# A change to a kernel

A Trainium2 kernel in raw Bass for eight cores. Each change is traced through the code before it is run; then its result is given, and at the end why.

## The inputs

From the reference program:

~~~python
D_MODEL = 1024
BATCH = 16
SEQ = 4096
DEPTH = 1
GRID_W = 64
CTX_LEN = 256
POOL_WIDTH = 512
POOL_WINDOWS = (2, 4, 8, 16)
POOL_GROUPS = len(POOL_WINDOWS)
POOL_GC = POOL_WIDTH // POOL_GROUPS
N_HEADS = 16
N_KV_HEADS = 4
GROUP = N_HEADS // N_KV_HEADS
HEAD_DIM = 64
ATTN_WIDTH = N_HEADS * HEAD_DIM
KV_WIDTH = N_KV_HEADS * HEAD_DIM
WINDOW = 128
Q_BLOCK = 128
ROPE_BASE = 10000.0
ROPE_AXIS_DIM = HEAD_DIM // 2
EPS = 1e-6
NEG_INF = -1e30
SPLITS = (POOL_WIDTH, POOL_WIDTH, ATTN_WIDTH, KV_WIDTH, KV_WIDTH, ATTN_WIDTH, 2 * D_MODEL)
IN_WIDTH = POOL_WIDTH * 2 + ATTN_WIDTH * 2 + KV_WIDTH * 2 + 2 * D_MODEL
K_OFF = 2 * POOL_WIDTH + ATTN_WIDTH
V_OFF = K_OFF + KV_WIDTH
kernel_name = "hybrid_pool_window_gqa_dit_block"
def setup_inputs(seed: int = 0) -> dict:
    key = jax.random.key(seed)
    ks = jax.random.split(key, 16)
    f32 = jnp.float32
    nrm = lambda k, shp, s: jax.random.normal(k, shp, f32) * s
    return {
        "x": nrm(ks[0], (BATCH, SEQ, D_MODEL), 1.0),
        "c": nrm(ks[1], (BATCH, D_MODEL), 1.0),
        "ctx": nrm(ks[2], (BATCH, CTX_LEN, D_MODEL), 1.0),
        "c_ctx": nrm(ks[3], (D_MODEL,), 1.0),
        "w_mod": nrm(ks[4], (DEPTH, D_MODEL, 3 * D_MODEL), 0.5 * D_MODEL ** -0.5),
        "b_mod": nrm(ks[5], (DEPTH, 3 * D_MODEL), 0.02),
        "norm_pre_g": 1.0 + nrm(ks[6], (DEPTH, D_MODEL), 0.05),
        "norm_post_g": 1.0 + nrm(ks[7], (DEPTH, D_MODEL), 0.05),
        "w_in": nrm(ks[8], (DEPTH, D_MODEL, IN_WIDTH), D_MODEL ** -0.5),
        "pool_w": nrm(ks[9], (DEPTH, POOL_GROUPS, POOL_GC, POOL_GC), POOL_GC ** -0.5),
        "pool_scale": 0.5 + nrm(ks[10], (DEPTH, POOL_WIDTH), 0.1),
        "sink": nrm(ks[11], (DEPTH, N_HEADS), 0.5),
        "w_branch_a": nrm(ks[12], (DEPTH, POOL_WIDTH, D_MODEL), POOL_WIDTH ** -0.5),
        "w_branch_b": nrm(ks[13], (DEPTH, ATTN_WIDTH, D_MODEL), ATTN_WIDTH ** -0.5),
        "w_out": nrm(ks[14], (DEPTH, D_MODEL, D_MODEL), D_MODEL ** -0.5),
    }
~~~

## The kernel

This version passes the check below. Parts that the changes do not touch are left out, as marked.

~~~python
import numpy as np
from contextlib import ExitStack
import concourse.bass as bass
import concourse.mybir as mybir
from concourse.ap import AP
from concourse.bass_utils import run_bass_kernel_spmd
F32 = mybir.dt.float32
BF16 = mybir.dt.bfloat16
AF = mybir.ActivationFunctionType
ALU = mybir.AluOpType
D = 1024
NCORES = 8
BPC = 2
CTX = 256
EPS = 1e-6
HP = [0, 4, 1, 5, 2, 6, 3, 7, 8, 12, 9, 13, 10, 14, 11, 15]
POOL_WINDOWS = (2, 4, 8, 16)
ENGINES = ("pe", "act", "dve", "pool", "sp")
class Buf:
    __slots__ = ("name", "last_w", "readers", "excl", "touch")
    def __init__(self, name, excl=False):
        self.name = name
        self.last_w = None
        self.readers = []
        self.touch = 0
        self.excl = excl
class Tracker:
    def __init__(self):
        self.ops = {e: [] for e in ENGINES}
        self.count = {}
        self.known = {e: {} for e in ENGINES}
        self.snap = {}
        self.opn = 0
    def _need(self, eng, ev, waits):
        if ev is None:
            return
        key, val = ev
        if eng == "pe" and key == "pe":
            return
        if self.known[eng].get(key, 0) >= val:
            return
        if val > self.count.get(key, 0):
            raise RuntimeError(f"pending event {ev} needed by {eng}")
        waits[key] = max(waits.get(key, 0), val)
    def _apply_waits(self, eng, waits):
        kn = self.known[eng]
        for key, val in waits.items():
            if kn.get(key, 0) < val:
                kn[key] = val
            sn = self.snap.get((key, val))
            if sn:
                for k2, v2 in sn.items():
                    if kn.get(k2, 0) < v2:
                        kn[k2] = v2
    def emit(self, eng, fn, reads=(), writes=(), inc=True, dma_sem=None):
        waits = {}
        self.opn += 1
# ... lines 58 to 86 left out
        for b in writes:
            b.last_w = ev
            b.readers = []
        self.ops[eng].append((sorted(waits.items()), fn, incspec))
        return ev
    def barrier(self):
        allv = dict(self.count)
        for eng in ENGINES:
            waits = {}
            for key, val in allv.items():
                if val > 0 and self.known[eng].get(key, 0) < val:
                    if eng == "pe" and key == "pe":
                        continue
                    waits[key] = val
            self._apply_waits(eng, waits)
            if waits:
                self.ops[eng].append((sorted(waits.items()), None, None))
    def final_wait(self, eng, keys):
        waits = {k: self.count[k] for k in keys if self.count.get(k, 0) > 0}
        self._apply_waits(eng, waits)
        self.ops[eng].append((sorted(waits.items()), None, None))
    def replay_engine(self, eng, eobj, sems):
        for waits, fn, incspec in self.ops[eng]:
            for key, val in waits:
                eobj.wait_ge(sems[key], val)
            if fn is None:
                continue
            ins = fn(eobj)
            if incspec is not None:
                ins.then_inc(sems[incspec[0]], incspec[1])
# ... lines 117 to 146 left out
def build_program(L, STOP=0):
    NT = L // 128
    nc = bass.Bass("TRN2", target_bir_lowering=False)
    def din(name, shape):
        return nc.dram_tensor(name, list(shape), F32, kind="ExternalInput").ap()
# ... lines 152 to 169 left out
    y_d = nc.dram_tensor("y", [BPC, L, D], F32, kind="ExternalOutput").ap()
    ggs_d = nc.dram_tensor("gg_scr", [BPC, D], F32, kind="ExternalOutput").ap()
    tr = Tracker()
    E = tr.emit
    es = ExitStack()
    semkeys = list(ENGINES)
    def pstep(t):
        return t[:].ap[0][0]
    def view(t, off, dims):
        a = t[:]
        return AP(a.tensor, a.offset + off, [[a.ap[0][0], 128]] + [list(d) for d in dims])
    def pview(t, p0, pn, off, dims):
        a = t[p0:p0 + pn]
        return AP(a.tensor, a.offset + off, [[a.ap[0][0], pn]] + [list(d) for d in dims])
    with es:
        def sb(name, shape, dt, stack=es):
            return stack.enter_context(nc.sbuf_tensor("s_" + name, list(shape), dt))
        Wtok = sb("Wtok", [128, 8, 3072], BF16)
        Wfeat = sb("Wfeat", [128, 8, 2560], BF16)
        Wa = sb("Wa", [128, 4, D], BF16)
        Wb = sb("Wb", [128, 8, D], BF16)
        Wo = sb("Wo", [128, 8, D], BF16)
        Wp = sb("Wp", [128, 4, 128], BF16)
        ident = sb("ident", [128, 128], BF16)
        band = sb("band", [128, 640], BF16)
        mh = sb("mh", [128, 1], F32)
        gs = sb("gs", [128, 32], F32)
        sh = sb("sh", [128, 32], F32)
        gg = sb("gg", [128, D], F32)
        esink = sb("esink", [128, 16], F32)
        kTc = sb("kTc", [128, 2, CTX], BF16)
        vc = sb("vc", [128, 2, 4, 66], BF16)
        NPB = 7
        pball = es.enter_context(nc.psum_tensor("pball", [128, NPB * 512], F32))
        tbank = es.enter_context(nc.psum_tensor("tbank", [128, 1024], BF16))
        pbuf = [Buf(f"pb{i}", excl=True) for i in range(NPB)]
        tbuf = Buf("tbank", excl=True)
        busy = set()
        def claim(js):
            tr.opn += 1
            for j in js:
                pbuf[j].touch = tr.opn
        def next_bank():
            j = min((q for q in range(NPB) if q not in busy), key=lambda q: pbuf[q].touch)
            claim([j])
            return pball[:, j * 512:(j + 1) * 512], pbuf[j]
        def next_pair():
            j = min((q for q in range(NPB - 1) if not busy & {q, q + 1}), key=lambda q: max(pbuf[q].touch, pbuf[q + 1].touch))
            claim([j, j + 1])
            return j, [pbuf[j], pbuf[j + 1]]
        def hold_pair():
            j, bufs = next_pair()
            busy.update((j, j + 1))
            return j, bufs
        def release(j):
            busy.difference_update((j, j + 1))
        def pbv(j, off, dims):
            return view(pball, j * 512 + off, dims)
        B = {}
        def bf(name):
            if name not in B:
                B[name] = Buf(name)
            return B[name]
        dma_sems = []
        def dsem(name):
            if name not in dma_sems:
                dma_sems.append(name)
            return name
        E("pool", lambda e: e.memset(mh[:], -0.5), writes=[bf("mh")])
        def ld(dst_ap, src_ap, bname):
            s_ = dsem("d_" + bname)
            E("sp", lambda e: e.dma_start(out=dst_ap, in_=src_ap), writes=[bf(bname)], dma_sem=s_)
        with ExitStack() as ps_:
            identf = sb("identf", [128, 128], F32, ps_)
            NS = 5
            stg = [sb(f"stg{i}", [128, 1536], F32, ps_) for i in range(NS)]
            pscl = sb("pscl", [128, 512], F32, ps_)
            sinkb = sb("sinkb", [128, 16], F32, ps_)
            E("pool", lambda e: e.memset(identf[:], 0.0), writes=[bf("identf")])
            E("pool", lambda e: e.affine_select(out=identf[:], in_=identf[:], pattern=[[-1, 128]],
                                                compare_op=ALU.not_equal, fill=1.0, base=0, channel_multiplier=1),
              reads=[bf("identf")], writes=[bf("identf")])
            E("pool", lambda e: e.tensor_copy(out=ident[:], in_=identf[:]), reads=[bf("identf")], writes=[bf("ident")])
            ld(pscl[:], pscale_d.partition_broadcast(128), "pscl")
            ld(sinkb[:], sink_d.partition_broadcast(128), "sinkb")
            cast_rr = {"i": 0, "s": 0}
            def load_cast(dst_ap, src_ap, n, dst_buf, mul_ap=None):
                si = cast_rr["s"] % NS
                cast_rr["s"] += 1
                sbuf_ = bf(f"stg{si}")
                s_ = dsem(f"d_stg{si}")
                E("sp", lambda e: e.dma_start(out=stg[si][:, 0:n], in_=src_ap), writes=[sbuf_], dma_sem=s_)
                if mul_ap is not None:
                    E("dve", lambda e: e.tensor_tensor(out=dst_ap, in0=stg[si][:, 0:n], in1=mul_ap, op=ALU.mult),
                      reads=[sbuf_, bf("pscl")], writes=[dst_buf])
# ... lines 265 to 302 left out
            def load_wmod(blk):
                wi = blk % 2
                E("sp", lambda e: e.dma_start(
                    out=wst[wi][:], in_=wmod_d[:, blk * 512:(blk + 1) * 512].rearrange("(k p) n -> p k n", p=128)),
                  writes=[bf(f"wst{wi}")], dma_sem=dsem(f"d_wst{wi}"))
# ... lines 308 to 362 left out
        NX = 3
        NR = 3
        NPT = 6
        xs_ = [sb(f"xt{i}", [128, D], F32) for i in range(NX)]
        ropet = [sb(f"ropet{i}", [128, 128], F32) for i in range(NX)]
        xsb = sb("xsb", [128, D], BF16)
        hT = [sb(f"hT{i}", [128, 8, 128], BF16) for i in range(3)]
        qrot = sb("qrot", [128, D], BF16)
        yb = sb("yb", [128, D], BF16)
        krot = sb("krot", [128, 256], BF16)
        rt1 = sb("rt1", [128, 512], F32)
        rt2 = sb("rt2", [128, 512], F32)
        qT = sb("qT", [128, 8, 128], BF16)
        kT = [sb(f"kT{i}", [128, 2, 128], BF16) for i in range(NR)]
        Vr = [sb(f"Vr{i}", [128, 4, 66], BF16) for i in range(NR)]
        xa = [sb(f"xa{i}", [128, 512], BF16) for i in range(NR)]
        ttmp = sb("ttmp", [128, 512], BF16)
        Gb = sb("Gb", [128, D], BF16)
        Gbr = sb("Gbr", [128, 512], F32)
        Ga = sb("Ga", [128, 512], BF16)
        Tm = sb("Tm", [128, 2, 512], BF16)
        PT = [sb(f"PT{i}", [128, 2, 512], BF16) for i in range(NPT)]
        pooled = sb("pooled", [128, 512], BF16)
        ybT = sb("ybT", [128, 8, 128], BF16)
        mgT = sb("mgT", [128, 8, 128], BF16)
        mu = [sb(f"mu{i}", [128, 512], F32) for i in range(2)]
        mv = sb("mv", [128, 512], F32)
        small = sb("small", [128, 64], F32)
        for i in range(NR):
            E("pool", lambda e, i=i: e.memset(Vr[i][:, :, 64:66], 1.0), writes=[bf(f"Vr{i}")])
        E("pool", lambda e: e.memset(vc[:, :, :, 64:66], 1.0), writes=[bf("vc")])
        c_eps1 = float(D * EPS)
        c_eps2 = float(D * 16.0 * EPS)
# ... lines 396 to 401 left out
        NW = len(work)
        def issue_load(k):
            if k >= NW:
                return
            kind, b, i = work[k]
            slot = k % NX
            src = ctx_d if kind == "ctx" else x_d
            E("sp", lambda e: e.dma_start(out=xs_[slot][:], in_=src[b, i * 128:(i + 1) * 128, :]),
              writes=[bf(f"xt{slot}")], dma_sem=dsem(f"d_x{slot}"))
            if kind == "lat":
                E("sp", lambda e: e.dma_start(out=ropet[slot][:], in_=rope_d[i]), writes=[bf(f"ropet{slot}")],
                  dma_sem=dsem(f"d_rope{slot}"))
        def norm_stat(k):
            if k >= NW:
                return
            xt = xs_[k % NX]
            xb = bf(f"xt{k % NX}")
            E("act", lambda e: e.activation(out=xsb[:], in_=xt[:], func=AF.Square, accum_out=small[:, 0:1]),
              reads=[xb], writes=[bf("xsb"), bf("ss")])
            E("dve", lambda e: e.tensor_scalar_add(out=small[:, 1:2], in0=small[:, 0:1], scalar1=c_eps1), reads=[bf("ss")], writes=[bf("ssb")])
            E("pool", lambda e: e.tensor_tensor(out=small[:, 2:3], in0=small[:, 1:2], in1=mh[:], op=ALU.pow),
              reads=[bf("ssb"), bf("mh")], writes=[bf("rstd")])
        def norm_scale(k):
            if k >= NW:
                return
            xt = xs_[k % NX]
            E("act", lambda e: e.activation(out=xsb[:], in_=xt[:], func=AF.Copy, scale=small[:, 2:3]),
              reads=[bf(f"xt{k % NX}"), bf("rstd")], writes=[bf("xsb")])
        def norm_T(k):
            if k >= NW:
                return
            h3 = k % 3
            j = 2 if work[k][0] == "ctx" else work[k][1]
            for c in range(8):
                E("pe", lambda e, c=c: e.transpose(out=tbank[:, c * 128:(c + 1) * 128], in_=xsb[:, c * 128:(c + 1) * 128], identity=ident[:]),
                  reads=[bf("xsb"), bf("ident")], writes=[tbuf], inc=(c == 7))
            for c in range(8):
                E("dve", lambda e, c=c: e.tensor_scalar(out=hT[h3][:, c, :], in0=tbank[:, c * 128:(c + 1) * 128],
                                                        scalar1=gs[:, c * 4 + j:c * 4 + j + 1], scalar2=sh[:, c * 4 + j:c * 4 + j + 1],
                                                        op0=ALU.mult, op1=ALU.add),
                  reads=[tbuf, bf("gs"), bf("sh")], writes=[bf(f"hT{h3}_{c}")])
        def proj_tok(k, nb):
            pb, pbb = next_bank()
            h3 = k % 3
            for c in range(8):
                E("pe", lambda e, c=c: e.matmul(out=pb, lhsT=hT[h3][:, c, :], rhs=Wtok[:, c, nb * 512:(nb + 1) * 512],
                                                start=(c == 0), stop=(c == 7)),
                  reads=[bf(f"hT{h3}_{c}"), bf("Wtok")], writes=[pbb], inc=(c == 7))
            return pb, pbb
        def rope(pb, pbb, nheads, rslot, out_t, out_off, out_buf):
            n = nheads * 64
            rb = bf(f"ropet{rslot}")
            cc = view(ropet[rslot], 0, [[0, nheads], [1, 64]])
            po = pb.offset
            E("dve", lambda e: e.tensor_tensor(out=view(rt1, 0, [[64, nheads], [1, 64]]), in0=AP(pb.tensor, po, [pb.ap[0], [64, nheads], [1, 64]]), in1=cc, op=ALU.mult),
              reads=[pbb, rb], writes=[bf("rt1")])
            for a in range(2):
                E("dve", lambda e, a=a: e.tensor_tensor(out=view(rt2, 32 * a, [[64, nheads], [16, 2], [1, 16]]),
                                                        in0=AP(pb.tensor, po + 32 * a + 16, [pb.ap[0], [64, nheads], [-16, 2], [1, 16]]),
                                                        in1=view(ropet[rslot], 64 + 32 * a, [[0, nheads], [16, 2], [1, 16]]), op=ALU.mult),
                  reads=[pbb, rb], writes=[bf(f"rt2_{a}")])
            E("pool", lambda e: e.tensor_tensor(out=out_t[:, out_off:out_off + n], in0=rt1[:, 0:n], in1=rt2[:, 0:n], op=ALU.add),
              reads=[bf("rt1"), bf("rt2_0"), bf("rt2_1")], writes=[out_buf])
        def v_copy(pb, pbb, dst, dbuf):
            E("act", lambda e: e.activation(out=dst, in_=AP(pb.tensor, pb.offset + 256, [pb.ap[0], [64, 4], [1, 64]]), func=AF.Copy),
              reads=[pbb], writes=[dbuf])
        def do_kv(k):
            ring = k % NR
            pb, pbb = proj_tok(k, 2)
            rope(pb, pbb, 4, k % NX, krot, 0, bf("krot"))
            v_copy(pb, pbb, Vr[ring][:, :, 0:64], bf(f"Vr{ring}"))
        def do_kT(k):
            ring = k % NR
            for c in range(2):
                E("pe", lambda e, c=c: e.transpose(out=tbank[:, c * 128:(c + 1) * 128], in_=krot[:, c * 128:(c + 1) * 128], identity=ident[:]),
                  reads=[bf("krot"), bf("ident")], writes=[tbuf], inc=(c == 1))
            E("dve", lambda e: e.tensor_copy(out=view(kT[ring], 0, [[1, 256]]), in_=tbank[:, 0:256]), reads=[tbuf], writes=[bf(f"kT{ring}")])
        def do_xa(k):
            ring = k % NR
            pb, pbb = proj_tok(k, 3)
            E("act", lambda e: e.activation(out=xa[ring][:], in_=pb, func=AF.Copy), reads=[pbb], writes=[bf(f"xa{ring}")])
        def do_q(k, nb):
            pb, pbb = proj_tok(k, nb)
            rope(pb, pbb, 8, k % NX, qrot, nb * 512, bf(f"qrot{nb}"))
        def do_qT(k):
            for c in range(8):
                E("pe", lambda e, c=c: e.transpose(out=tbank[:, c * 128:(c + 1) * 128], in_=qrot[:, c * 128:(c + 1) * 128], identity=ident[:]),
                  reads=[bf(f"qrot{c // 4}"), bf("ident")], writes=[tbuf], inc=(c == 7))
            E("dve", lambda e: e.tensor_copy(out=view(qT, 0, [[1, 1024]]), in_=tbank[:, :]), reads=[tbuf], writes=[bf("qT")])
        def stage_ctx(k):
            t = work[k][2]
            pb, pbb = proj_tok(k, 2)
            E("act", lambda e: e.activation(out=krot[:], in_=AP(pb.tensor, pb.offset, [pb.ap[0], [1, 256]]), func=AF.Copy), reads=[pbb], writes=[bf("krot")])
            v_copy(pb, pbb, vc[:, t, :, 0:64], bf("vc"))
            for c in range(2):
                E("pe", lambda e, c=c: e.transpose(out=tbank[:, c * 128:(c + 1) * 128], in_=krot[:, c * 128:(c + 1) * 128], identity=ident[:]),
                  reads=[bf("krot"), bf("ident")], writes=[tbuf], inc=(c == 1))
            E("dve", lambda e: e.tensor_copy(out=kTc[:, :, t * 128:(t + 1) * 128], in_=view(tbank, 0, [[128, 2], [1, 128]])),
              reads=[tbuf], writes=[bf("kTc")])
        pt_next = [0]
        late_out = []
        def attend(k):
            _, b, i = work[k]
            ring, rprev, rnext = k % NR, (k - 1) % NR, (k + 1) % NR
            slot = k % NX
            h3 = k % 3
            nk = k + 1 if i < NT - 1 else None
            blocks = {"self": (kT[ring], bf(f"kT{ring}"), 0, 128, Vr[ring], bf(f"Vr{ring}"), 0, None)}
            if i > 0:
                blocks["prev"] = (kT[rprev], bf(f"kT{rprev}"), 0, 128, Vr[rprev], bf(f"Vr{rprev}"), 0, 1)
            if i < NT - 1:
                blocks["next"] = (kT[rnext], bf(f"kT{rnext}"), 0, 128, Vr[rnext], bf(f"Vr{rnext}"), 0, -1)
            for t in range(2):
                blocks[f"c{t}"] = (kTc, bf("kTc"), t * 128, CTX, vc, bf("vc"), t * 264, None)
            held = {0: {}, 1: {}}
            def qk(p, name):
                if name not in blocks:
                    return
                kt, kb, koff, kpitch, _, _, _, tri = blocks[name]
                j, bufs = next_pair()
                for par in range(2):
                    rhs_q = pview(qT, 64 * par, 64, p * 512, [[128, 4], [1, 128]])
                    lk = pview(kt, 64 * par, 64, p * kpitch + koff, [[1, 128]])
                    E("pe", lambda e, par=par, rhs_q=rhs_q, lk=lk: e.matmul(out=pbv(j, par * 512, [[1, 512]]), lhsT=lk, rhs=rhs_q, start=True, stop=True),
                      reads=[kb, bf("qT")], writes=[bufs[par]])
                s = pt_next[0] % NPT
                pt_next[0] += 1
                held[p][name] = s
                E("act", lambda e: e.activation(out=view(PT[s], 0, [[1, 1024]]), in_=pbv(j, 0, [[1, 1024]]), func=AF.Exp, scale=0.125),
                  reads=bufs, writes=[bf(f"PT{s}")])
                if tri is not None:
                    E("pool", lambda e: e.affine_select(out=view(PT[s], 0, [[128, 8], [1, 128]]), in_=view(PT[s], 0, [[128, 8], [1, 128]]),
                                                        pattern=[[0, 8], [-tri, 128]], compare_op=ALU.is_ge, fill=0.0, base=0,
                                                        channel_multiplier=tri),
                      reads=[bf(f"PT{s}")], writes=[bf(f"PT{s}")])
            def pv(p):
                j, bufs = hold_pair()
                names = list(held[p])
                for par in range(2):
                    for r in range(4):
                        for ti, name in enumerate(names):
                            _, _, _, _, vt, vb, voff, _ = blocks[name]
                            s = held[p][name]
                            last = ti == len(names) - 1
                            E("pe", lambda e, par=par, r=r, ti=ti, s=s, vt=vt, voff=voff, last=last: e.matmul(
                                out=pbv(j, par * 512 + r * 128, [[1, 65]]), lhsT=PT[s][:, par, r * 128:(r + 1) * 128],
                                rhs=view(vt, voff + (2 * p + par) * 66, [[1, 65]]), start=(ti == 0), stop=last),
                              reads=[bf(f"PT{s}"), vb], writes=[bufs[par]], inc=(r == 3 and last))
                d0 = 8 + 16 * p
                den = view(small, d0, [[4, 2], [1, 4]])
                E("dve", lambda e: e.tensor_tensor(out=den, in0=pbv(j, 64, [[512, 2], [128, 4]]),
                                                   in1=view(esink, 8 * p, [[1, 2], [2, 4]]), op=ALU.add),
                  reads=bufs + [bf("esink")], writes=[bf(f"den{p}")])
                E("dve", lambda e: e.reciprocal(out=small[:, d0 + 8:d0 + 16], in_=small[:, d0:d0 + 8]), reads=[bf(f"den{p}")], writes=[bf(f"rec{p}")])
                E("pool", lambda e: e.tensor_tensor(out=view(Gbr, 0, [[256, 2], [64, 4], [1, 64]]), in0=view(Gb, p * 512, [[64, 2], [128, 4], [1, 64]]),
                                                    in1=view(small, d0 + 8, [[4, 2], [1, 4], [0, 64]]), op=ALU.mult),
                  reads=[bf("Gb0"), bf("Gb1"), bf(f"rec{p}")], writes=[bf("Gbr")])
                def fin():
                    release(j)
                    E("dve", lambda e: e.tensor_tensor(out=view(yb, p * 512, [[64, 2], [128, 4], [1, 64]]), in0=pbv(j, 0, [[512, 2], [128, 4], [1, 64]]),
                                                       in1=view(Gbr, 0, [[256, 2], [64, 4], [1, 64]]), op=ALU.mult),
                      reads=bufs + [bf("Gbr")], writes=[bf(f"yb{p}")])
                return fin
            def feat_group(ch0):
                pb, pbb = next_bank()
                for c4 in range(4):
                    ch = ch0 + c4
                    for c in range(8):
                        E("pe", lambda e, c4=c4, ch=ch, c=c: e.matmul(
                            out=pb[:, c4 * 128:(c4 + 1) * 128], lhsT=Wfeat[:, c, ch * 128:(ch + 1) * 128], rhs=hT[h3][:, c, :],
                            start=(c == 0), stop=(c == 7)),
                          reads=[bf(f"hT{h3}_{c}"), bf("Wfeat")], writes=[pbb], inc=(c == 7 and c4 == 3))
                return pb, pbb
            def silu_gate(pb, pbb, dst, dbuf):
                E("act", lambda e: e.activation(out=ttmp[:], in_=pb, func=AF.Tanh, scale=0.5), reads=[pbb], writes=[bf("ttmp")])
                E("dve", lambda e: e.scalar_tensor_tensor(out=dst, in0=ttmp[:], scalar=1.0, in1=pb, op0=ALU.add, op1=ALU.mult),
                  reads=[bf("ttmp"), pbb], writes=[dbuf])
            def do_gb(nb):
                pb, pbb = proj_tok(k, 4 + nb)
                silu_gate(pb, pbb, Gb[:, nb * 512:(nb + 1) * 512], bf(f"Gb{nb}"))
            def do_ga():
                pb, pbb = feat_group(0)
                silu_gate(pb, pbb, Ga[:], bf("Ga"))
            def do_gm(half, rd):
                pb, pbb = feat_group(4 + half * 8 + rd * 4)
                E("act", lambda e: e.activation(out=Tm[:, half, :], in_=pb, func=AF.Tanh, scale=0.5), reads=[pbb], writes=[bf(f"Tm{half}")])
            def do_pool1():
                pb, pbb = next_bank()
                for g in range(4):
                    def mm(rs, c0, c1, boff, start, stop, g=g):
                        E("pe", lambda e: e.matmul(out=pb[:, g * 128 + c0:g * 128 + c1], lhsT=xa[rs][:, g * 128:(g + 1) * 128],
                                                   rhs=band[:, boff:boff + c1 - c0], start=start, stop=stop),
                          reads=[bf(f"xa{rs}"), bf("band")], writes=[pbb], inc=(g == 3 and rs == (rnext if i < NT - 1 else rprev)))
                    mid, edge = g * 128, 512 + g * 32
                    if i == 0:
                        mm(ring, 0, 8, edge, True, True)
                        mm(ring, 8, 128, mid + 8, True, False)
                    elif i == NT - 1:
                        mm(ring, 120, 128, edge + 8, True, True)
                        mm(ring, 0, 120, mid, True, False)
                    else:
                        mm(ring, 0, 128, mid, True, False)
                    if i > 0:
                        mm(rprev, 0, 8, edge + 16, False, i == NT - 1)
                    if i < NT - 1:
                        mm(rnext, 120, 128, edge + 24, False, True)
                E("dve", lambda e: e.tensor_copy(out=pooled[:], in_=pb), reads=[pbb], writes=[bf("pooled")])
            def do_pool2():
                pb, pbb = next_bank()
                for g in range(4):
                    E("pe", lambda e, g=g: e.matmul(out=pb[:, g * 128:(g + 1) * 128], lhsT=Wp[:, g, :], rhs=pooled[:, g * 128:(g + 1) * 128],
                                                    start=True, stop=True),
                      reads=[bf("pooled"), bf("Wp")], writes=[pbb], inc=(g == 3))
                E("dve", lambda e: e.tensor_tensor(out=pooled[:], in0=pb, in1=Ga[:], op=ALU.mult),
                  reads=[pbb, bf("Ga")], writes=[bf("pooled")])
            def do_A(rd):
                pa, pab = next_bank()
                for c4 in range(4):
                    cd = rd * 4 + c4
                    for c in range(4):
                        E("pe", lambda e, c4=c4, cd=cd, c=c: e.matmul(out=pa[:, c4 * 128:(c4 + 1) * 128], lhsT=Wa[:, c, cd * 128:(cd + 1) * 128],
                                                                     rhs=pooled[:, c * 128:(c + 1) * 128], start=(c == 0), stop=(c == 3)),
                          reads=[bf("pooled"), bf("Wa")], writes=[pab], inc=(c == 3 and c4 == 3))
                E("dve", lambda e: e.scalar_tensor_tensor(out=mu[rd][:], in0=Tm[:, 0, :], scalar=1.0, in1=pa, op0=ALU.add, op1=ALU.mult),
                  reads=[bf("Tm0"), pab], writes=[bf(f"mu{rd}")])
            def do_B(rd):
                pbk, pbkb = next_bank()
                for c4 in range(4):
                    cd = rd * 4 + c4
                    for c in range(8):
                        E("pe", lambda e, c4=c4, cd=cd, c=c: e.matmul(out=pbk[:, c4 * 128:(c4 + 1) * 128], lhsT=Wb[:, c, cd * 128:(cd + 1) * 128],
                                                                     rhs=ybT[:, c, :], start=(c == 0), stop=(c == 7)),
                          reads=[bf(f"ybT{c // 4}"), bf("Wb")], writes=[pbkb], inc=(c == 7 and c4 == 3))
                E("dve", lambda e: e.scalar_tensor_tensor(out=mv[:], in0=Tm[:, 1, :], scalar=1.0, in1=pbk, op0=ALU.add, op1=ALU.mult),
                  reads=[bf("Tm1"), pbkb], writes=[bf("mv")])
                E("pool", lambda e: e.tensor_tensor(out=view(mgT, rd * 512, [[1, 512]]), in0=mu[rd][:], in1=mv[:], op=ALU.add),
                  reads=[bf(f"mu{rd}"), bf("mv")], writes=[bf(f"mgT{rd}")])
            def do_ybT():
                for c in range(8):
                    E("pe", lambda e, c=c: e.transpose(out=tbank[:, c * 128:(c + 1) * 128], in_=yb[:, c * 128:(c + 1) * 128], identity=ident[:]),
                      reads=[bf(f"yb{c // 4}"), bf("ident")], writes=[tbuf], inc=(c == 7))
                for hh in range(2):
                    E("dve", lambda e, hh=hh: e.tensor_copy(out=view(ybT, hh * 512, [[1, 512]]), in_=tbank[:, hh * 512:(hh + 1) * 512]),
                      reads=[tbuf], writes=[bf(f"ybT{hh}")])
            def do_out():
                j, bufs = hold_pair()
                for kh in range(2):
                    for nb in range(2):
                        for c in range(4 * kh, 4 * kh + 4):
                            E("pe", lambda e, nb=nb, c=c: e.matmul(out=pbv(j, nb * 512, [[1, 512]]), lhsT=mgT[:, c, :], rhs=Wo[:, c, nb * 512:(nb + 1) * 512],
                                                                   start=(c == 0), stop=(c == 7)),
                              reads=[bf(f"mgT{c // 4}"), bf("Wo")], writes=[bufs[nb]], inc=(c == 7))
                E("act", lambda e: e.activation(out=xsb[:], in_=pbv(j, 0, [[1, 1024]]), func=AF.Square, accum_out=small[:, 3:4]),
                  reads=bufs, writes=[bf("xsb"), bf("ss2")])
                E("dve", lambda e: e.tensor_scalar_add(out=small[:, 5:6], in0=small[:, 3:4], scalar1=c_eps2), reads=[bf("ss2")], writes=[bf("ss2s")])
                E("pool", lambda e: e.tensor_tensor(out=small[:, 6:7], in0=small[:, 5:6], in1=mh[:], op=ALU.pow),
                  reads=[bf("ss2s"), bf("mh")], writes=[bf("r2")])
                def fin():
                    release(j)
                    for nb in range(2):
                        sc_, scb = (mv, bf("mv")) if nb else (Gbr, bf("Gbr"))
                        E("dve", lambda e, nb=nb, sc_=sc_: e.scalar_tensor_tensor(out=sc_[:], in0=pbv(j, nb * 512, [[1, 512]]), scalar=small[:, 6:7],
                                                                                 in1=gg[:, nb * 512:(nb + 1) * 512], op0=ALU.mult, op1=ALU.mult),
                          reads=[bufs[nb], bf("r2"), bf("gg")], writes=[scb])
                        E("pool", lambda e, nb=nb, sc_=sc_: e.tensor_tensor(out=xs_[slot][:, nb * 512:(nb + 1) * 512], in0=xs_[slot][:, nb * 512:(nb + 1) * 512],
                                                                           in1=sc_[:], op=ALU.add),
                          reads=[scb, bf(f"xt{slot}")], writes=[bf(f"xt{slot}")])
                    E("sp", lambda e: e.dma_start(out=y_d[b, i * 128:(i + 1) * 128, :], in_=xs_[slot][:]), reads=[bf(f"xt{slot}")],
                      writes=[bf(f"xt{slot}")], dma_sem=dsem(f"d_y{slot}"))
                return fin
            qk(0, "self")
            if nk is not None:
                do_kv(nk)
            qk(0, "prev")
            fin = late_out.pop()() if late_out else None
            qk(0, "c0")
            if nk is not None:
                do_kT(nk)
                do_q(nk, 0)
            if fin is not None:
                fin()
            issue_load(k + 2)
            qk(0, "next")
            if nk is not None:
                do_q(nk, 1)
            qk(0, "c1")
            if nk is not None:
                do_xa(nk)
            qk(1, "self")
            do_gb(0)
            fin0 = pv(0)
            qk(1, "prev")
            do_gb(1)
            do_pool1()
            qk(1, "next")
            fin0()
            do_ga()
            qk(1, "c0")
            do_gm(0, 0)
            qk(1, "c1")
            do_pool2()
            if nk is not None:
                do_qT(nk)
            norm_stat(k + 2)
            do_gm(1, 0)
            fin1 = pv(1)
            do_A(0)
            do_gm(0, 1)
            norm_scale(k + 2)
            fin1()
            do_ybT()
            do_A(1)
            do_B(0)
            norm_T(k + 2)
            do_gm(1, 1)
            do_B(1)
            late_out.append(do_out)
            if nk is None:
                late_out.pop()()()
        def fetch(k):
            issue_load(k)
            norm_stat(k)
            norm_scale(k)
            norm_T(k)
        issue_load(1)
        fetch(0)
        norm_stat(1)
        norm_scale(1)
        norm_T(1)
        for k in range(NW):
            kind, b, i = work[k]
            if kind == "ctx":
                if i == 0:
                    E("sp", lambda e, b=b: e.dma_start(out=gg[:], in_=ggs_d[b:b + 1, :].partition_broadcast(128)),
                      reads=[bf("ggs")], writes=[bf("gg")], dma_sem=dsem("d_gg"))
                stage_ctx(k)
                fetch(k + 2)
                continue
            if i == 0:
                do_kv(k)
                do_q(k, 0)
                do_q(k, 1)
                do_kT(k)
                do_xa(k)
                do_qT(k)
            attend(k)
        tr.final_wait("sp", [k for k in dma_sems if k.startswith("d_y")])
        print("sbuf remaining", nc.sbuf_bytes_remaining, {e: len(tr.ops[e]) for e in ENGINES})
        sems = {}
        for k in list(ENGINES) + dma_sems:
            sems[k] = es.enter_context(nc.semaphore(k))
        with nc.Block() as block:
            @block.sync
            def _(e):
                tr.replay_engine("sp", e, sems)
            @block.scalar
            def _(e):
                tr.replay_engine("act", e, sems)
            @block.vector
            def _(e):
                tr.replay_engine("dve", e, sems)
            @block.gpsimd
            def _(e):
                tr.replay_engine("pool", e, sems)
            @block.tensor
            def _(e):
                tr.replay_engine("pe", e, sems)
# ... lines 769 to 802 left out
_PROGRAMS = {}
# ... lines 804 to 809 left out
    Bn, L, _ = x.shape
# ... lines 811 to 831 left out
def kernel(**inputs):
    return kernel_impl(**inputs)
~~~

## The check

Each version is built for the chip and then run in the instruction-level simulator with its race detector on. The run must end, and the outputs must be finite and agree with the reference within bounds. A version can fail by a data race, a semaphore race, a deadlock, NaN or inf, wrong values, a read of memory that it has not written, or a refusal by the build. The simulator fills memory that was never written with NaN and refuses most reads of bytes that still belong to an earlier tile.

## Change 1, to the kernel above

~~~diff
--- before.py
+++ after.py
@@ -190,7 +190,6 @@
         Wb = sb("Wb", [128, 8, D], BF16)
         Wo = sb("Wo", [128, 8, D], BF16)
         Wp = sb("Wp", [128, 4, 128], BF16)
-        ident = sb("ident", [128, 128], BF16)
         band = sb("band", [128, 640], BF16)
         mh = sb("mh", [128, 1], F32)
         gs = sb("gs", [128, 32], F32)
@@ -199,11 +198,9 @@
         esink = sb("esink", [128, 16], F32)
         kTc = sb("kTc", [128, 2, CTX], BF16)
         vc = sb("vc", [128, 2, 4, 66], BF16)
-        NPB = 7
+        NPB = 8
         pball = es.enter_context(nc.psum_tensor("pball", [128, NPB * 512], F32))
-        tbank = es.enter_context(nc.psum_tensor("tbank", [128, 1024], BF16))
         pbuf = [Buf(f"pb{i}", excl=True) for i in range(NPB)]
-        tbuf = Buf("tbank", excl=True)
         busy = set()
         def claim(js):
             tr.opn += 1
@@ -240,16 +237,10 @@
             s_ = dsem("d_" + bname)
             E("sp", lambda e: e.dma_start(out=dst_ap, in_=src_ap), writes=[bf(bname)], dma_sem=s_)
         with ExitStack() as ps_:
-            identf = sb("identf", [128, 128], F32, ps_)
             NS = 5
             stg = [sb(f"stg{i}", [128, 1536], F32, ps_) for i in range(NS)]
             pscl = sb("pscl", [128, 512], F32, ps_)
             sinkb = sb("sinkb", [128, 16], F32, ps_)
-            E("pool", lambda e: e.memset(identf[:], 0.0), writes=[bf("identf")])
-            E("pool", lambda e: e.affine_select(out=identf[:], in_=identf[:], pattern=[[-1, 128]],
-                                                compare_op=ALU.not_equal, fill=1.0, base=0, channel_multiplier=1),
-              reads=[bf("identf")], writes=[bf("identf")])
-            E("pool", lambda e: e.tensor_copy(out=ident[:], in_=identf[:]), reads=[bf("identf")], writes=[bf("ident")])
             ld(pscl[:], pscale_d.partition_broadcast(128), "pscl")
             ld(sinkb[:], sink_d.partition_broadcast(128), "sinkb")
             cast_rr = {"i": 0, "s": 0}
@@ -380,7 +371,7 @@
         Gb = sb("Gb", [128, D], BF16)
         Gbr = sb("Gbr", [128, 512], F32)
         Ga = sb("Ga", [128, 512], BF16)
-        Tm = sb("Tm", [128, 2, 512], BF16)
+        Tm = sb("Tm", [128, 3, 512], BF16)
         PT = [sb(f"PT{i}", [128, 2, 512], BF16) for i in range(NPT)]
         pooled = sb("pooled", [128, 512], BF16)
         ybT = sb("ybT", [128, 8, 128], BF16)
@@ -427,19 +418,23 @@
             xt = xs_[k % NX]
             E("act", lambda e: e.activation(out=xsb[:], in_=xt[:], func=AF.Copy, scale=small[:, 2:3]),
               reads=[bf(f"xt{k % NX}"), bf("rstd")], writes=[bf("xsb")])
+        def turn(name, out, src, reads, writes):
+            E("sp", lambda e: e.dma_start_transpose(out=out, in_=src), reads=reads, writes=writes, dma_sem=dsem("t_" + name))
         def norm_T(k):
+            if k >= NW:
+                return
+            h3 = k % 3
+            turn(f"x{h3}", hT[h3][:], xsb[:], [bf("xsb")], [bf(f"hT{h3}_{c}") for c in range(8)])
+        def modulate(k):
             if k >= NW:
                 return
             h3 = k % 3
             j = 2 if work[k][0] == "ctx" else work[k][1]
             for c in range(8):
-                E("pe", lambda e, c=c: e.transpose(out=tbank[:, c * 128:(c + 1) * 128], in_=xsb[:, c * 128:(c + 1) * 128], identity=ident[:]),
-                  reads=[bf("xsb"), bf("ident")], writes=[tbuf], inc=(c == 7))
-            for c in range(8):
-                E("dve", lambda e, c=c: e.tensor_scalar(out=hT[h3][:, c, :], in0=tbank[:, c * 128:(c + 1) * 128],
+                E("dve", lambda e, c=c: e.tensor_scalar(out=hT[h3][:, c, :], in0=hT[h3][:, c, :],
                                                         scalar1=gs[:, c * 4 + j:c * 4 + j + 1], scalar2=sh[:, c * 4 + j:c * 4 + j + 1],
                                                         op0=ALU.mult, op1=ALU.add),
-                  reads=[tbuf, bf("gs"), bf("sh")], writes=[bf(f"hT{h3}_{c}")])
+                  reads=[bf(f"hT{h3}_{c}"), bf("gs"), bf("sh")], writes=[bf(f"hT{h3}_{c}")])
         def proj_tok(k, nb):
             pb, pbb = next_bank()
             h3 = k % 3
@@ -472,10 +467,7 @@
             v_copy(pb, pbb, Vr[ring][:, :, 0:64], bf(f"Vr{ring}"))
         def do_kT(k):
             ring = k % NR
-            for c in range(2):
-                E("pe", lambda e, c=c: e.transpose(out=tbank[:, c * 128:(c + 1) * 128], in_=krot[:, c * 128:(c + 1) * 128], identity=ident[:]),
-                  reads=[bf("krot"), bf("ident")], writes=[tbuf], inc=(c == 1))
-            E("dve", lambda e: e.tensor_copy(out=view(kT[ring], 0, [[1, 256]]), in_=tbank[:, 0:256]), reads=[tbuf], writes=[bf(f"kT{ring}")])
+            turn(f"k{ring}", kT[ring][:], krot[:], [bf("krot")], [bf(f"kT{ring}")])
         def do_xa(k):
             ring = k % NR
             pb, pbb = proj_tok(k, 3)
@@ -483,21 +475,14 @@
         def do_q(k, nb):
             pb, pbb = proj_tok(k, nb)
             rope(pb, pbb, 8, k % NX, qrot, nb * 512, bf(f"qrot{nb}"))
-        def do_qT(k):
-            for c in range(8):
-                E("pe", lambda e, c=c: e.transpose(out=tbank[:, c * 128:(c + 1) * 128], in_=qrot[:, c * 128:(c + 1) * 128], identity=ident[:]),
-                  reads=[bf(f"qrot{c // 4}"), bf("ident")], writes=[tbuf], inc=(c == 7))
-            E("dve", lambda e: e.tensor_copy(out=view(qT, 0, [[1, 1024]]), in_=tbank[:, :]), reads=[tbuf], writes=[bf("qT")])
+        def do_qT(k, nb):
+            turn(f"q{nb}", qT[:, nb * 4:nb * 4 + 4, :], qrot[:, nb * 512:(nb + 1) * 512], [bf(f"qrot{nb}")], [bf(f"qT{nb}")])
         def stage_ctx(k):
             t = work[k][2]
             pb, pbb = proj_tok(k, 2)
             E("act", lambda e: e.activation(out=krot[:], in_=AP(pb.tensor, pb.offset, [pb.ap[0], [1, 256]]), func=AF.Copy), reads=[pbb], writes=[bf("krot")])
             v_copy(pb, pbb, vc[:, t, :, 0:64], bf("vc"))
-            for c in range(2):
-                E("pe", lambda e, c=c: e.transpose(out=tbank[:, c * 128:(c + 1) * 128], in_=krot[:, c * 128:(c + 1) * 128], identity=ident[:]),
-                  reads=[bf("krot"), bf("ident")], writes=[tbuf], inc=(c == 1))
-            E("dve", lambda e: e.tensor_copy(out=kTc[:, :, t * 128:(t + 1) * 128], in_=view(tbank, 0, [[128, 2], [1, 128]])),
-              reads=[tbuf], writes=[bf("kTc")])
+            turn("kc", kTc[:, :, t * 128:(t + 1) * 128], krot[:], [bf("krot")], [bf("kTc")])
         pt_next = [0]
         late_out = []
         def attend(k):
@@ -514,26 +499,30 @@
             for t in range(2):
                 blocks[f"c{t}"] = (kTc, bf("kTc"), t * 128, CTX, vc, bf("vc"), t * 264, None)
             held = {0: {}, 1: {}}
-            def qk(p, name):
-                if name not in blocks:
-                    return
-                kt, kb, koff, kpitch, _, _, _, tri = blocks[name]
-                j, bufs = next_pair()
-                for par in range(2):
-                    rhs_q = pview(qT, 64 * par, 64, p * 512, [[128, 4], [1, 128]])
-                    lk = pview(kt, 64 * par, 64, p * kpitch + koff, [[1, 128]])
-                    E("pe", lambda e, par=par, rhs_q=rhs_q, lk=lk: e.matmul(out=pbv(j, par * 512, [[1, 512]]), lhsT=lk, rhs=rhs_q, start=True, stop=True),
-                      reads=[kb, bf("qT")], writes=[bufs[par]])
-                s = pt_next[0] % NPT
-                pt_next[0] += 1
-                held[p][name] = s
-                E("act", lambda e: e.activation(out=view(PT[s], 0, [[1, 1024]]), in_=pbv(j, 0, [[1, 1024]]), func=AF.Exp, scale=0.125),
-                  reads=bufs, writes=[bf(f"PT{s}")])
-                if tri is not None:
-                    E("pool", lambda e: e.affine_select(out=view(PT[s], 0, [[128, 8], [1, 128]]), in_=view(PT[s], 0, [[128, 8], [1, 128]]),
-                                                        pattern=[[0, 8], [-tri, 128]], compare_op=ALU.is_ge, fill=0.0, base=0,
-                                                        channel_multiplier=tri),
-                      reads=[bf(f"PT{s}")], writes=[bf(f"PT{s}")])
+            def qk(*which):
+                todo = [(p, name) for p, name in which if name in blocks]
+                got = []
+                for p, name in todo:
+                    kt, kb, koff, kpitch, _, _, _, _ = blocks[name]
+                    j, bufs = next_pair()
+                    got.append((j, bufs))
+                    for par in range(2):
+                        rhs_q = pview(qT, 64 * par, 64, p * 512, [[128, 4], [1, 128]])
+                        lk = pview(kt, 64 * par, 64, p * kpitch + koff, [[1, 128]])
+                        E("pe", lambda e, j=j, par=par, rhs_q=rhs_q, lk=lk: e.matmul(out=pbv(j, par * 512, [[1, 512]]), lhsT=lk, rhs=rhs_q, start=True, stop=True),
+                          reads=[kb, bf(f"qT{p}")], writes=[bufs[par]], inc=(par == 1))
+                for (p, name), (j, bufs) in zip(todo, got):
+                    tri = blocks[name][7]
+                    s = pt_next[0] % NPT
+                    pt_next[0] += 1
+                    held[p][name] = s
+                    E("act", lambda e, s=s, j=j: e.activation(out=view(PT[s], 0, [[1, 1024]]), in_=pbv(j, 0, [[1, 1024]]), func=AF.Exp, scale=0.125),
+                      reads=bufs, writes=[bf(f"PT{s}")])
+                    if tri is not None:
+                        E("pool", lambda e, s=s, tri=tri: e.affine_select(out=view(PT[s], 0, [[128, 8], [1, 128]]), in_=view(PT[s], 0, [[128, 8], [1, 128]]),
+                                                                         pattern=[[0, 8], [-tri, 128]], compare_op=ALU.is_ge, fill=0.0, base=0,
+                                                                         channel_multiplier=tri),
+                          reads=[bf(f"PT{s}")], writes=[bf(f"PT{s}")])
             def pv(p):
                 j, bufs = hold_pair()
                 names = list(held[p])
@@ -555,7 +544,7 @@
                 E("dve", lambda e: e.reciprocal(out=small[:, d0 + 8:d0 + 16], in_=small[:, d0:d0 + 8]), reads=[bf(f"den{p}")], writes=[bf(f"rec{p}")])
                 E("pool", lambda e: e.tensor_tensor(out=view(Gbr, 0, [[256, 2], [64, 4], [1, 64]]), in0=view(Gb, p * 512, [[64, 2], [128, 4], [1, 64]]),
                                                     in1=view(small, d0 + 8, [[4, 2], [1, 4], [0, 64]]), op=ALU.mult),
-                  reads=[bf("Gb0"), bf("Gb1"), bf(f"rec{p}")], writes=[bf("Gbr")])
+                  reads=[bf(f"Gb{p}"), bf(f"rec{p}")], writes=[bf("Gbr")])
                 def fin():
                     release(j)
                     E("dve", lambda e: e.tensor_tensor(out=view(yb, p * 512, [[64, 2], [128, 4], [1, 64]]), in0=pbv(j, 0, [[512, 2], [128, 4], [1, 64]]),
@@ -584,7 +573,8 @@
                 silu_gate(pb, pbb, Ga[:], bf("Ga"))
             def do_gm(half, rd):
                 pb, pbb = feat_group(4 + half * 8 + rd * 4)
-                E("act", lambda e: e.activation(out=Tm[:, half, :], in_=pb, func=AF.Tanh, scale=0.5), reads=[pbb], writes=[bf(f"Tm{half}")])
+                t = half * (1 + rd)
+                E("act", lambda e: e.activation(out=Tm[:, t, :], in_=pb, func=AF.Tanh, scale=0.5), reads=[pbb], writes=[bf(f"Tm{t}")])
             def do_pool1():
                 pb, pbb = next_bank()
                 for g in range(4):
@@ -632,17 +622,12 @@
                         E("pe", lambda e, c4=c4, cd=cd, c=c: e.matmul(out=pbk[:, c4 * 128:(c4 + 1) * 128], lhsT=Wb[:, c, cd * 128:(cd + 1) * 128],
                                                                      rhs=ybT[:, c, :], start=(c == 0), stop=(c == 7)),
                           reads=[bf(f"ybT{c // 4}"), bf("Wb")], writes=[pbkb], inc=(c == 7 and c4 == 3))
-                E("dve", lambda e: e.scalar_tensor_tensor(out=mv[:], in0=Tm[:, 1, :], scalar=1.0, in1=pbk, op0=ALU.add, op1=ALU.mult),
-                  reads=[bf("Tm1"), pbkb], writes=[bf("mv")])
+                E("dve", lambda e: e.scalar_tensor_tensor(out=mv[:], in0=Tm[:, 1 + rd, :], scalar=1.0, in1=pbk, op0=ALU.add, op1=ALU.mult),
+                  reads=[bf(f"Tm{1 + rd}"), pbkb], writes=[bf("mv")])
                 E("pool", lambda e: e.tensor_tensor(out=view(mgT, rd * 512, [[1, 512]]), in0=mu[rd][:], in1=mv[:], op=ALU.add),
                   reads=[bf(f"mu{rd}"), bf("mv")], writes=[bf(f"mgT{rd}")])
-            def do_ybT():
-                for c in range(8):
-                    E("pe", lambda e, c=c: e.transpose(out=tbank[:, c * 128:(c + 1) * 128], in_=yb[:, c * 128:(c + 1) * 128], identity=ident[:]),
-                      reads=[bf(f"yb{c // 4}"), bf("ident")], writes=[tbuf], inc=(c == 7))
-                for hh in range(2):
-                    E("dve", lambda e, hh=hh: e.tensor_copy(out=view(ybT, hh * 512, [[1, 512]]), in_=tbank[:, hh * 512:(hh + 1) * 512]),
-                      reads=[tbuf], writes=[bf(f"ybT{hh}")])
+            def do_ybT(p):
+                turn(f"y{p}", ybT[:, p * 4:p * 4 + 4, :], yb[:, p * 512:(p + 1) * 512], [bf(f"yb{p}")], [bf(f"ybT{p}")])
             def do_out():
                 j, bufs = hold_pair()
                 for kh in range(2):
@@ -669,65 +654,72 @@
                     E("sp", lambda e: e.dma_start(out=y_d[b, i * 128:(i + 1) * 128, :], in_=xs_[slot][:]), reads=[bf(f"xt{slot}")],
                       writes=[bf(f"xt{slot}")], dma_sem=dsem(f"d_y{slot}"))
                 return fin
-            qk(0, "self")
+            prior = late_out.pop() if late_out else None
+            qk((0, "self"), (0, "prev"))
             if nk is not None:
                 do_kv(nk)
-            qk(0, "prev")
-            fin = late_out.pop()() if late_out else None
-            qk(0, "c0")
+                do_kT(nk)
+            if prior:
+                prior[0](0)
+            qk((0, "c0"), (0, "c1"))
+            if prior:
+                prior[0](1)
             if nk is not None:
-                do_kT(nk)
                 do_q(nk, 0)
+            qk((0, "next"), (1, "self"))
+            do_gb(0)
+            fin = prior[1]() if prior else None
+            if nk is not None:
+                do_q(nk, 1)
             if fin is not None:
                 fin()
+            fin0 = pv(0)
             issue_load(k + 2)
-            qk(0, "next")
+            qk((1, "prev"), (1, "c0"))
+            fin0()
+            do_ybT(0)
             if nk is not None:
-                do_q(nk, 1)
-            qk(0, "c1")
+                do_qT(nk, 0)
+            qk((1, "c1"), (1, "next"))
+            if nk is not None:
+                do_qT(nk, 1)
+            do_gb(1)
             if nk is not None:
                 do_xa(nk)
-            qk(1, "self")
-            do_gb(0)
-            fin0 = pv(0)
-            qk(1, "prev")
-            do_gb(1)
+            do_ga()
+            norm_stat(k + 2)
             do_pool1()
-            qk(1, "next")
-            fin0()
-            do_ga()
-            qk(1, "c0")
             do_gm(0, 0)
-            qk(1, "c1")
+            norm_scale(k + 2)
+            norm_T(k + 2)
+            fin1 = pv(1)
             do_pool2()
-            if nk is not None:
-                do_qT(nk)
-            norm_stat(k + 2)
             do_gm(1, 0)
-            fin1 = pv(1)
+            fin1()
+            do_ybT(1)
             do_A(0)
             do_gm(0, 1)
-            norm_scale(k + 2)
-            fin1()
-            do_ybT()
+            modulate(k + 2)
             do_A(1)
-            do_B(0)
-            norm_T(k + 2)
             do_gm(1, 1)
-            do_B(1)
-            late_out.append(do_out)
+            late_out.append((do_B, do_out))
             if nk is None:
-                late_out.pop()()()
+                late_out.pop()
+                do_B(0)
+                do_B(1)
+                do_out()()
         def fetch(k):
             issue_load(k)
             norm_stat(k)
             norm_scale(k)
             norm_T(k)
+            modulate(k)
         issue_load(1)
         fetch(0)
         norm_stat(1)
         norm_scale(1)
         norm_T(1)
+        modulate(1)
         for k in range(NW):
             kind, b, i = work[k]
             if kind == "ctx":
@@ -743,7 +735,8 @@
                 do_q(k, 1)
                 do_kT(k)
                 do_xa(k)
-                do_qT(k)
+                do_qT(k, 0)
+                do_qT(k, 1)
             attend(k)
         tr.final_wait("sp", [k for k in dma_sems if k.startswith("d_y")])
         print("sbuf remaining", nc.sbuf_bytes_remaining, {e: len(tr.ops[e]) for e in ENGINES})
~~~

### Trace

1. The diff, in order.
 - `ident`, `identf` and their three pool instructions go; `NPB` becomes 8; `tbank` and `tbuf` go.
 - `Tm` grows to [128, 3, 512].
 - `turn` issues `dma_start_transpose` from SP on semaphore `t_<name>`. `norm_T` becomes one transpose into `hT[h3]`, and `modulate` scales `hT` in place on DVE.
 - `do_kT`, `do_qT(k, nb)`, `stage_ctx` and `do_ybT(p)` use `turn`; buffer `qT` splits into `qT0`/`qT1`.
 - `qk` takes a list, issues all its matmuls, then all its exponentials; its increment comes only at par 1.
 - `pv` reads `Gb{p}` only. `do_gm` writes `Tm[half*(1+rd)]`; `do_B` reads `Tm[1+rd]`.
 - `attend` is reordered; `do_B` and `do_out` of tile k run inside tile k+1.

2. PSUM space. `pball` is 8 × 512 fp32 = 16 KiB per partition, which is all eight banks the Trainium skill's PSUM page gives. With `tbank` removed, the sum is exactly 16,384 bytes. It fits.

3. SBUF space, per partition. Persistent tensors before: Wtok 49152, Wfeat 40960, Wa 8192, Wb 16384, Wo 16384, Wp 1024, ident 256, band 1280, mh 4, gs and sh 256, gg 4096, esink 64, kTc 1024, vc 1056: 140,132. The main-loop tensors, from xt 12288 and PT 12288 down to small 256, add 70,960, giving 211,092. The change is +1024 − 256, so 211,860. About 208 KiB is usable: about 1,000 bytes remain, enough for rounding of `mh` and similar small tensors. The prep stack only shrinks.

4. Do deleted names survive? No printed line names `ident`, `tbank` or `tbuf` afterwards. The left-out prep lines are unseen and no verdict is built on them.

5. Are the transposes legal? `turn` issues from SP, which is HWDGE; destinations are SBUF; `xsb`, `krot`, `qrot`, `yb` and their targets are all BF16; 128 partitions is a multiple of 16. Offsets such as `nb*4*128*2` = 1024 bytes and `t*128*2` = 256 bytes are 32-byte aligned. For `hT`, input [128 tokens, 1024] becomes output [128, 8, 128], feature within chunk on partitions, the layout the old eight transposes gave. `kTc[:, :, t*128:...]` is [128, 2, 128] with pitch 256. The Trainium skill does not say how this call blocks a three-dimensional output; the shapes agree with the chunked reading, but do not prove it.

6. Can two transposes corrupt each other? The Trainium skill's DMA page names transposes on different streams as the danger. Every `turn` uses `E("sp", ...)`, so there is one stream, and ordinary loads beside it need nothing.

7. Semaphores of `turn`. Could two DMAs share one in flight? `t_kc` is used at t = 0 and t = 1; both write `kTc`, and the second has the first as `last_w`, thus waits for 16 before it issues. `t_x0` is reused at k and k+3: the later write follows PE readers of `hT0_c`, which waited for `modulate`, which waited for the DMA. `t_q0`, `t_y0` and `t_k{ring}` are ordered the same way by their matmul readers. Each wait is for a full multiple of 16.

8. `qk` increments. The par 0 matmul has no increment, but par 1 follows at once with one, before any exponential reads `bufs`. So the pending event is covered when `_need` compares it with `count`. Emit's inner lines are left out; `proj_tok` uses the same visible pattern of one increment at the end.

9. Can the two pairs of one `qk` overlap? If so the second matmul would destroy scores before the exponential. With nothing held there are eight banks: after (3,4), say, pairs 0-1 and 6-7 remain untouched. `qk((1,"prev"),(1,"c0"))` runs with `pv(0)` held. Held (1,2): free 0,3..7; choosing (4,5) leaves (6,7), choosing (5,6) leaves (3,4). Held (3,4): (1,2) leaves (5,6). Held (2,3) with (5,6) leaves (0,1). Held (5,6) with (1,2) leaves (3,4). `max(touch)` prefers a pair without the just-claimed banks, so they are disjoint. The held output pair is released by `fin()` before `pv(0)` holds.

10. `PT` slots. Middle tile starting at slot 0: p=0 self, prev, c0, c1, next take 0–4, (1,self) takes 5. `pv(0)` is emitted before (1,prev) and (1,c0) reuse 0 and 1, then (1,c1) and (1,next) take 2 and 3. `pv(1)` reads 5,0,1,2,3, all intact. At i = 0 and i = 31 one neighbour is absent and fewer slots are used.

11. `qT` reuse. All five p=0 scores precede `do_qT(nk, 0)`; all p=1 scores precede `do_qT(nk, 1)`. Both `do_q(nk, ...)` come earlier, so `qrot` is new. `rhs_q` at `p*512` lies wholly inside the half named `qT{p}`. On the first tile both halves are written before `attend`.

12. Delayed `do_B`. Tile k+1 first runs `prior[0](0)` and `(1)`, reading `ybT0`, `ybT1`, `Tm1`, `Tm2`, `mu0`, `mu1`. In that tile `do_ybT(0)`, `do_gm(1, 0)` and `do_A(0)` all come later, so nothing is overwritten early. `Tm0` is used by `do_A(0)` before `do_gm(0, 1)` and by `do_A(1)` after. The last tile pops and runs both `do_B` calls and `do_out()()` itself, after both `do_ybT`.

13. `Gb` and `Gbr`. `do_gb(0)` precedes `pv(0)`; `view(Gb, p*512, ...)` reaches p*512 to p*512+511 only. `do_gb(1)` precedes `pv(1)`. `fin()` uses `Gbr` before `pv(0)` refills it; `fin0` reads it before `pv(1)`.

14. `xt`, `hT` and `xsb`. The output of k−1 uses slot (k−1)%3 = (k+2)%3; `fin()` stores it before `issue_load(k + 2)`. `norm_T(k + 2)` overwrites `hT[(k-1)%3]`, whose feature matmuls ended with tile k−1's issue; `do_B` reads no `hT`. `modulate(k + 2)` precedes tile k+1, which projects k+2. In-place addresses coincide exactly, not partially shifted. `xsb` is next written only after the transpose's reader event.

15. Pool branch and hang. `do_xa(nk)` precedes `do_pool1`; `do_ga` precedes `do_pool2`; `do_A` follows. Does SP's longer queue close a cycle? Each wait names an event already counted, because `_need` raises otherwise; waits therefore point backward in emission order.

16. No printed line yields a fault. The riskiest access is the chunked transpose read by `modulate` and the matmuls; ordering is closed by `writes` with `dma_sem=dsem("t_" + name)`, layout rests on the chunked reading of step 5. The remaining risk is that reading, a builder rule on that call or a left-out use of a deleted name. The forecast is a pass.

Verdict before the run: it passes the check (chance of passing: 75 in 100).

### Result

The version passed the check.

## Why change 1 passed

A near version read memory that it had not written, or went out of bounds:

~~~text
RuntimeError: Attempt to read data for sbuf tensor s_Gb (id: 67) accessed memory that's potentially conflicting with
  - s_screp1 (line 186, 
~~~

From that version to this one:

~~~diff
--- before.py
+++ after.py
@@ -545,5 +545,5 @@
                 E("pool", lambda e: e.tensor_tensor(out=view(Gbr, 0, [[256, 2], [64, 4], [1, 64]]), in0=view(Gb, p * 512, [[64, 2], [128, 4], [1, 64]]),
                                                     in1=view(small, d0 + 8, [[4, 2], [1, 4], [0, 64]]), op=ALU.mult),
-                  reads=[bf("Gb0"), bf("Gb1"), bf(f"rec{p}")], writes=[bf("Gbr")])
+                  reads=[bf(f"Gb{p}"), bf(f"rec{p}")], writes=[bf("Gbr")])
                 def fin():
                     release(j)
@@ -668,13 +668,13 @@
                 do_q(nk, 0)
             qk((0, "next"), (1, "self"))
+            do_gb(0)
             fin = prior[1]() if prior else None
-            fin0 = pv(0)
+            if nk is not None:
+                do_q(nk, 1)
             if fin is not None:
                 fin()
+            fin0 = pv(0)
             issue_load(k + 2)
             qk((1, "prev"), (1, "c0"))
-            if nk is not None:
-                do_q(nk, 1)
-            do_gb(0)
             fin0()
             do_ybT(0)
~~~

The easiest place to break was the gate read in `pv`. Its Pool multiply reads `view(Gb, p * 512, [[64, 2], [128, 4], [1, 64]])`, whose largest offset is p·512 + 64 + 384 + 63 = p·512 + 511, so each p needs only its own half.

The passing version issues `do_gb(0)` before `fin0 = pv(0)`, and `do_gb(1)` before `pv(1)`. So `silu_gate` has recorded `Gb0` and `Gb1` as written, and `reads=[bf(f"Gb{p}"), bf(f"rec{p}")]` makes Pool wait for that write.

The near version issued `pv(0)` first and `do_gb(0)` after the next `qk`. On the first latent tile `Gb0` had no writer, and `_need` returns at once for `ev is None`. The message names `s_Gb` against `s_screp1`, apparently a prep-stage tensor whose bytes `Gb` reuses. It prints no instruction, but `pv` holds the only printed read of `Gb`.

The rule comes from the code: the tracker orders a read only after a write already emitted. Naming both halves could not help. By the code, later tiles, which the message does not show, would go wrong as well: `pv(0)` would fill `Gbr` from the previous tile's `Gb0`, and the previous tile's output `fin()`, issued there between `pv(0)` and `fin0()`, would then overwrite `Gbr` with its own products before `fin0` read it. The diff removes this second fault too, by moving `fin()` ahead of `pv(0)`.

Dropping `Gb1` from the p=0 read is safe because those bytes are not read.

On a chip. No chip run of this version is shown, and a pass in the simulator leaves that open.

The trace in hindsight. The forecast was right. Step 13 decided it: "`do_gb(0)` precedes `pv(0)`", with the half's span recounted as p·512 to p·512 + 511. It did not ask what the first tile would read in the other order, which is what the near run shows. Step 3's total recounts to 211,860, with about 1,000 bytes left. Steps 7 and 8 rest partly on `emit`, whose inner lines are left out; step 4 leaves prep lines unseen; step 5 guesses the chunked layout. The pass settles, in the simulator, that the build accepts the transposes, that their layout gives right values and that no deleted name is used.

To carry over. When stages are reordered under a tracker that orders a read only after writes already emitted, check for each moved call that the producer of the bytes it reads is emitted first, starting with the first trip, where the bytes may still belong to an earlier tensor.
